# A change to a kernel

A Trainium2 kernel in raw Bass. Each change is traced through the code before it is run; then its result is given, and at the end why.

## The inputs

From the reference program:

~~~python
D_MODEL = 1024
BATCH = 1
SEQ = 512
DEPTH = 1
D_MIX = D_MODEL
ATTN_HEAD_DIM = 64
ATTN_HEADS = (D_MIX // 2) // ATTN_HEAD_DIM
ATTN_KV_HEADS = 2
ATTN_WIDTH = ATTN_HEADS * ATTN_HEAD_DIM
ATTN_KV_WIDTH = ATTN_KV_HEADS * ATTN_HEAD_DIM
WINDOW = 128
BLOCK = 128
ROPE_THETA = 10000.0
GLA_HEADS = 4
GLA_WIDTH = D_MIX - ATTN_WIDTH
GLA_DV = GLA_WIDTH // GLA_HEADS
GLA_DK = GLA_DV // 2
GLA_QK_WIDTH = GLA_HEADS * GLA_DK
GLA_GATE_RANK = 16
GLA_GATE_TAU = 16.0
GLA_CHUNK = 64
D_FF = 2816
PLE_DIM = 256
EPS = 1e-6
IN_SIZES = (ATTN_WIDTH, ATTN_KV_WIDTH, ATTN_KV_WIDTH,
            GLA_QK_WIDTH, GLA_QK_WIDTH, GLA_WIDTH, GLA_GATE_RANK, GLA_WIDTH)
D_IN = sum(IN_SIZES)
DEPTH_2 = 2
CHUNK = 64
Q_BLOCK = 128
ROPE_THETA_2 = 500000.0
ROPE_FRACTION = 4
NORM_EPS = 1e-6
N_MIXERS = 2
DIFF_HEAD_DIM = 64
DIFF_HEADS = D_MODEL // (2 * DIFF_HEAD_DIM)
DIFF_V_DIM = 2 * DIFF_HEAD_DIM
DSA_HEAD_DIM = 64
DSA_HEADS = D_MODEL // DSA_HEAD_DIM
DSA_Q_RANK = D_MODEL // 4
def setup_inputs(seed=0):
    out = dict(first_inputs(seed))
    for name, value in second_inputs(seed + 1).items():
        if name != "x":
            out[name + "_2"] = value
    return out
def setup_inputs(seed=0):
    import zlib
    import numpy as np
    out = dict(_drawn_inputs(seed))
    spreads = {}
    factors = {'q_norm': 7.131,
     'k_norm': 6.378,
     'attn_sinks': 7.237,
     'gla_b_gate': 2.745,
     'ple_gate_norm': 4.716,
     'norm_mix_2': 2.681,
     'norm_mlp_2': 2.733,
     'diff_q_norm_2': 5.074,
     'diff_k_norm_2': 5.011,
     'diff_lam_k1_2': 6.801,
     'diff_subln_2': 4.07,
     'dsa_cq_norm_2': 7.723,
     'dsa_q_norm_2': 8.0,
     'dsa_k_norm_2': 8.0}
    for name, (base, spread) in spreads.items():
        noise = np.random.default_rng([zlib.crc32(name.encode()), seed]).standard_normal(out[name].shape)
        drawn = base * np.exp(spread * noise) if base else spread * noise
        out[name] = __import__('jax').numpy.asarray(drawn.astype(out[name].dtype))
    for name, factor in factors.items():
        out[name] = (out[name] * factor).astype(out[name].dtype)
    return out
~~~

## The kernel

This version passes the check below. Parts that the changes do not touch are left out, as marked.

~~~python
from contextlib import ExitStack
import math
import numpy as np
import concourse.bass as bass
from concourse import mybir
F32 = mybir.dt.float32
F32R = mybir.dt.float32r
BF16 = mybir.dt.bfloat16
I32 = mybir.dt.int32
U8 = mybir.dt.uint8
ALU = mybir.AluOpType
ACT = mybir.ActivationFunctionType
AX = mybir.AxisListType
P = 128
D = 1024
S = 512
KT = D // P
NT = S // P
BC = 256
EPS = 1e-6
BIG = 1e30
HD = 64
# ... lines 23 to 38 left out
def constants():
    c = {}
    p = np.arange(P)
    c["c_ident"] = np.eye(P, dtype=np.float32)
    sel = np.zeros((P, 3, 46), np.float32)
    sel[p, 0, 14 + p // HD] = 1 / HD
    sel[:, 1, 14:16] = 1 / P
    sel[:, 2, 14:16] = 1 / 256
    c["c_sel"] = sel.reshape(P, -1)
    spread = np.zeros((P, KT * P), np.float32)
    spread[np.arange(KT * P) // HD, np.arange(KT * P)] = 1
    c["c_spread"] = spread
    rot = np.zeros((P, P), np.float32)
    for h0 in (0, HD):
        for i in range(32):
            rot[h0 + 32 + i, h0 + i] = -1
            rot[h0 + i, h0 + 32 + i] = 1
    c["c_rot"] = rot
    d = p % HD
    inv1 = np.power(np.float32(10000.0), -(2 * (d % 32)).astype(np.float32) / np.float32(64))
    inv2 = np.power(np.float32(500000.0), -(2 * (d // 4 % 8)).astype(np.float32) / np.float32(16))
    c["c_inv"] = np.stack([inv1, inv2], 1).astype(np.float32)
    c["c_pos"] = np.arange(S, dtype=np.float32)[None]
    qi, kj = p[:, None], np.arange(2 * P)[None]
    rel = kj - P - qi
    band = np.where((rel <= 0) & (rel > -P), 0, -BIG).astype(np.float32)
    first = np.where(kj < P, -BIG, band).astype(np.float32)
    chunk = np.where((qi < 64) & (np.arange(P)[None] >= 64), -BIG, 0).astype(np.float32)
    c["c_mask"] = np.concatenate([first, band, chunk], 1)
# ... lines 68 to 70 left out
    c["c_level"] = np.stack(lev, 1).astype(np.float32).reshape(P, -1)
    half = np.zeros((P, 2, P), np.float32)
# ... lines 73 to 76 left out
def plan():
    at, n = {}, 0
    for name, groups, per in (("ffn1", GROUPS1, 2), ("mix", None, 10), ("wout1", None, 4), ("ffn2", GROUPS1, 2),
                              ("gate", None, 4), ("diff", None, 12), ("wout2", None, 4),
                              ("mlp0", GROUPS2, 1), ("dsa", None, 12), ("wout3", None, 4),
# ... lines 82 to 96 left out
def program(nc, io, out):
    at = plan()
    NB = at["end"]
    ctx = ExitStack()
    with ctx:
        def sb(name, shape, dt=F32):
            return ctx.enter_context(nc.sbuf_tensor(name, shape, dt))
        sems = {}
        def sem(name):
            if name not in sems:
                sems[name] = ctx.enter_context(nc.semaphore(name))
            return sems[name]
        x_res = sb("x_res", [P, KT, S])
        w_raw = sb("w_raw", [P, 2, KT * BC])
        w_hi = sb("w_hi", [P, 2, KT * BC], F32R)
        w_lo = sb("w_lo", [P, 2, KT * BC], F32R)
        base = nc.sbuf_base() if callable(nc.sbuf_base) else nc.sbuf_base
        region = sb("region", [P, 4 * KT + 4, S])
        region_at = base
        KB = KT * S * 4
        def alias(name, shape, dt, offset):
            return nc.alloc_sbuf_tensor_at(name, shape, dt, offset=region_at + offset)
        xg_hi = alias("xg_hi", [P, KT, S], F32R, 0)
        xg_lo = alias("xg_lo", [P, KT, S], F32R, KB)
        h_hi = alias("h_hi", [P, KT, S], F32R, 2 * KB)
        h_lo = alias("h_lo", [P, KT, S], F32R, 3 * KB)
        free_x = alias("free_x", [P, 2 * KT, S], F32, 0)
        free_h = alias("free_h", [P, 2 * KT, S], F32, 2 * KB)
        xg2_hi, xg2_lo, h2_hi, h2_lo, free_x2, free_h2 = h_hi, h_lo, xg_hi, xg_lo, free_h, free_x
        level = alias("level", [P, 8, P], U8, 2 * KB + 14 * S * 4)
        wgu = alias("wgu", [16, 256], F32, 2 * KB + 15 * S * 4)
        rstd = alias("rstd", [P, S], F32, 4 * KB)
        rstd_tok = sb("rstd_tok", [P, NT])
        buf_a = sb("buf_a", [P, 2, S])
        buf_b = sb("buf_b", [P, 2, S])
        buf_c = sb("buf_c", [P, 2, S])
        buf_d_at = nc.sbuf_base() if callable(nc.sbuf_base) else nc.sbuf_base
        buf_d = sb("buf_d", [P, 2, S])
        ssq = alias("ssq", [P, S], F32, 4 * KB + S * 4)
        sq = alias("sq", [P, 2, S], F32, 4 * KB + 2 * S * 4)
        rs_hi = alias("rs_hi", [P, S], F32R, 4 * KB + S * 4)
        rs_lo = nc.alloc_sbuf_tensor_at("rs_lo", [P, S], F32R, offset=buf_d_at)
        rs_wide = buf_d[:, 1, :]
        rs_sq = sb("rs_sq", [P, P])
        cos_t = sb("cos_t", [P, S])
        sin_t = sb("sin_t", [P, S])
        arena_at = nc.sbuf_base() if callable(nc.sbuf_base) else nc.sbuf_base
        arena = sb("arena", [P, 10752])
        p_hi = nc.alloc_sbuf_tensor_at("p_hi", [P, 2, S], F32R, offset=arena_at + 9728 * 4)
        p_lo = nc.alloc_sbuf_tensor_at("p_lo", [P, 2, S], F32R, offset=arena_at)
        kmask = nc.alloc_sbuf_tensor_at("kmask", [P, NT - 1, 2 * S], BF16, offset=arena_at + 8192 * 4)
        gains = sb("gains", [P, G_ROWS])
        gcol = sb("gcol", [P, 8])
        ident = sb("ident", [P, P])
        ident_bf = sb("ident_bf", [P, P], BF16)
        sel = sb("sel", [P, 3, 46])
        spread = sb("spread", [P, KT * P], F32R)
        rot = sb("rot", [P, P])
        inv = sb("inv", [P, 2])
        mask_bf = sb("mask_bf", [P, 5 * P], BF16)
        mean = sb("mean", [P, P])
        eps = sb("eps", [P, 1])
        one = sb("one", [P, 1])
        sm = sb("sm", [P, 96])
        psum = ctx.enter_context(nc.psum_tensor("psum", [P, 8, S], F32))
        bank = [psum[:, i, :] for i in range(8)]
        TILES = {"gq": 5, "gla": 4, "dq": 8, "dk": 8, "sub": 8, "cq": 2, "kx": 1, "sk": 8, "sq": 8}
        def use(name, kind, v=0):
            if name in ("a2", "a3"):
                per = {"_oc": KT, "_hi": 0}.get(kind, KT * NT)
                return sem("pairs" + kind), v + (per if name == "a3" else 0)
            users = {"_hi": ("gla", "sub", "cq"), "_rot": ("gq",), "_sin": ("gq",), "_cos": ("gq",),
                     "_out": ("gq", "gla", "sub", "cq")}.get(kind, tuple(TILES))
            each = {"_rms": lambda n: 1, "_rs": lambda n: 1, "_sq": lambda n: (TILES[n] + 1) // 2,
                    "_msq": lambda n: (TILES[n] + 1) // 2}.get(kind, TILES.get)
            return sem("norm" + kind), v + sum(each(n) for n in users[:users.index(name)])
# ... lines 173 to 179 left out
        def wait_lo(e, c, j=0):
            e.wait_ge(sem("lo_done"), 2 * j + (c + 1))
        def load(e, c, j, src, nk=KT, cols=BC):
            if c >= 2 or not isinstance(j, int):
                e.wait_ge(sem("lo_done"), 2 * j + (c - 1))
            dst = w_raw[:, c % 2, :].rearrange("p (k f) -> p k f", f=BC)[:, 0:nk, 0:cols]
            e.dma_start(dst, src).then_inc(sem(f"landed{c % 2}"), 16)
        def used(c):
            if c == at["dsa"] + 3:
                return 2 * 2 * BC
            return KT * BC
        def hi(e, c, j=0):
            if c >= NB:
                return
            e.wait_ge(sem(f"landed{c % 2}"), 16 * j + 16 * (c // 2 + 1))
# ... lines 195 to 197 left out
            e.activation(w_hi[:, c % 2, 0:n], w_raw[:, c % 2, 0:n], ACT.Copy).then_inc(sem("hi_done"), 1)
        def lo(e, c, j=0):
            if c >= NB:
                return
            e.wait_ge(sem("hi_done"), 2 * j + (c + 1))
            n = used(c)
            e.tensor_tensor(w_lo[:, c % 2, 0:n], w_raw[:, c % 2, 0:n], w_hi[:, c % 2, 0:n].bitcast(F32),
                            ALU.subtract).then_inc(sem("lo_done"), 1)
# ... lines 206 to 259 left out
        GN = {
# ... lines 261 to 292 left out
        def _(sp):
            tok = io["x"].rearrange("a (n p) d -> p (a n) d", p=P)
            xin = arena[:, 0:4096].rearrange("p (n d) -> p n d", n=NT)
            stack = buf_d[:, 0, 0:P]
# ... lines 297 to 314 left out
            for g, name in ((G_QN, "q_norm"), (G_KN, "k_norm"), (G_DQ, "diff_q_norm_2"), (G_DK, "diff_k_norm_2"),
                            (G_SQ, "dsa_q_norm_2"), (G_SK, "dsa_k_norm_2")):
                for half in range(2):
                    n_rows += 1
                    sp.dma_start(stack[g:g + 1, HD * half:HD * half + HD], io[name]).then_inc(sem("gain_rows"), 16)
            for g, names in ((G_LQ, ("diff_lam_q1_2", "diff_lam_q2_2")), (G_LK, ("diff_lam_k1_2", "diff_lam_k2_2"))):
                for half in range(2):
                    n_rows += 1
                    sp.dma_start(stack[g:g + 1, HD * half:HD * half + HD], io[names[half]]).then_inc(sem("gain_rows"), 16)
# ... lines 324 to 328 left out
            sp.dma_start(rot[:], io["c_rot"]).then_inc(sem("const_b"), 16)
            sp.dma_start(inv[:], io["c_inv"]).then_inc(sem("const_b"), 16)
            sp.wait_ge(sem("x_copied"), KT)
            sp.dma_start(arena[:, 0:5 * P], io["c_mask"]).then_inc(sem("const_c"), 16)
            sp.dma_start(arena[0:1, 1024:1536], io["c_pos"]).then_inc(sem("const_c"), 16)
            sp.dma_start(arena[:, 2048:2304], io["c_half"]).then_inc(sem("const_c"), 16)
            sp.dma_start(arena[:, 3072:4096], io["c_spread"]).then_inc(sem("const_c"), 16)
            def ffn(name, groups, wg, wu, wd, skip=0, between=None):
                f0 = 0
                for g, tiles in enumerate(groups):
                    c = at[name, g, "up"]
                    if wg is not None:
                        vg, vu = rows(wg, 0, KT), rows(wu, 0, KT)
# ... lines 342 to 371 left out
            kk, kswap = arena[:, 2048:2560], arena[:, 2560:3072]
            sp.wait_ge(*use("gq", "_out", 5))
            sp.dma_start(kswap[0:HD, :], kk[HD:P, :]).then_inc(sem("kswap"), 16)
            sp.dma_start(kswap[HD:P, :], kk[0:HD, :]).then_inc(sem("kswap"), 16)
# ... lines 376 to 379 left out
            sp.dma_start(arena[0:1, 1024:1536].bitcast(I32), io["positions_2"]).then_inc(sem("p_in"), 16)
            def load_proj():
                c = at["proj"]
                sp.wait_ge(sem("lo_done"), c - 1)
                sp.dma_start(w_raw[:, c % 2, :].rearrange("p (k f) -> p k f", k=2),
                             rows(io["ple_w_proj"][0], 0, 2)).then_inc(sem(f"landed{c % 2}"), 16)
            ffn("ffn2", GROUPS1, io["ffn2_w_gate"][0], io["ffn2_w_up"][0], io["ffn2_w_down"][0], between=load_proj)
            plain("gate", io["ple_w_gate"][0], 4)
            def gather(r, name, z, i):
# ... lines 389 to 391 left out
                for h in range(2):
                    sp.dma_start(buf_a[HD * h:HD * h + HD, r % 2, :],
                                 z[HD * h:HD * h + 16, 4 * i:4 * i + 4, :]).then_inc(packed(r)[0], 16)
            def scatter(r, z, i):
                sp.wait_ge(sem("rope_sum"), r + 1)
                for h in range(2):
                    sp.dma_start(z[HD * h:HD * h + 16, 4 * i:4 * i + 4, :],
                                 buf_b[HD * h:HD * h + HD, r % 2, :]).then_inc(turned_back(r)[0], 16)
# ... lines 400 to 419 left out
            def load2(c, w, cols):
                sp.wait_ge(sem("lo_done"), c - 1)
                sp.dma_start(w_raw[:, c % 2, 0:2 * cols].rearrange("p (k f) -> p k f", k=2),
                             rows(w, 0, 2)).then_inc(sem(f"landed{c % 2}"), 16)
# ... lines 424 to 430 left out
            for h in range(2):
                sp.dma_start(buf_a[HD * h:HD * h + HD, 0, :], qi[HD * h:HD * h + 16, 0:4, :]).then_inc(packed(PACK["qi"])[0], 16)
            sp.wait_ge(*use("kx", "_nrm", 1))
            sp.dma_start(buf_a[0:HD:4, 1, :], ki[0:16, :]).then_inc(packed(PACK["kx"])[0], 16)
            sp.dma_start(ki[HD + 16:P, :], ki[16:HD, :]).then_inc(sem("kswap"), 16)
# ... lines 436 to 438 left out
            for h in range(2):
                sp.dma_start(ki[HD * h:HD * h + 16, :], buf_b[0:HD:4, 1, :]).then_inc(turned_back(PACK["kx"])[0], 16)
# ... lines 441 to 463 left out
        def _(pe):
            def mm(out, lhsT, rhs, start=True, stop=True):
                return pe.matmul(out, lhsT, rhs, start=start, stop=stop)
# ... lines 467 to 488 left out
            def tok_part(c, m, width, per_bank, after=None, a=(xg_hi, xg_lo), mid=None):
                for t in range(NT):
                    dst = two(c, m + t // per_bank)[:, (t % per_bank) * width:(t % per_bank + 1) * width]
# ... lines 492 to 534 left out
            def gn_stat(name, i):
# ... lines 536 to 539 left out
                for j in range(d["pairs"][i].shape[1]):
                    idx = d["tiles"][2 * i + j][2]
                    first, final = 2 * i + j == 0, 2 * i + j == len(d["tiles"]) - 1
                    for n in range(NT):
                        last = mm(bank[4][32 * n:32 * n + 32, 0:P], sel[:, d["sel"], 14 - 2 * idx:46 - 2 * idx],
                                  squares(name, i)[:, j, n * P:(n + 1) * P], first, final)
                last.then_inc(use(name, "_msq")[0], 1)
            def rotate(i):
# ... lines 548 to 550 left out
                mm(bank[4 + i % 2], rot[:], buf_a[:, i % 2, :]).then_inc(use("gq", "_rot")[0], 1)
            def gn_step(name, i, rope=False):
                idx = GN[name]["tiles"][i][2]
                if i == 0:
                    pe.wait_ge(*use(name, "_rs", 1))
                if (name, i) == ("sk", 0):
                    pe.wait_ge(sem("dot_relu"), 24)
                before = use(name, "_nrm", i - 1)
                if before[1] > 0:
                    pe.wait_ge(*before)
                dst = spread_bank(i)
                mm(dst, spread[:, idx * P:(idx + 1) * P], rs_hi[:], True, False)
                mm(dst, spread[:, idx * P:(idx + 1) * P], rs_lo[:], False, True).then_inc(use(name, "_bc")[0], 1)
                if rope and i >= 1:
                    rotate(i - 1)
            def rope_turn(r):
                pe.wait_ge(*packed(r))
                if r:
                    pe.wait_ge(sem("rope_sin"), r)
                mm(bank[5], rot[:], buf_a[:, r % 2, :]).then_inc(sem("rope_rot"), 1)
            pe.wait_ge(sem("const_a"), 16)
            pe.wait_ge(sem("gain_rows"), 16 * 30)
            pe.transpose(bank[7][:, 0:G_ROWS], buf_d[0:G_ROWS, 0, 0:P], ident[0:G_ROWS, 0:G_ROWS]).then_inc(sem("gains_t"), 1)
            pe.wait_ge(sem("x_in"), 16 * NT)
            for k in range(KT):
                if k >= 3:
                    pe.wait_ge(sem("x_copied"), k - 2)
                for n in range(NT):
                    last = pe.transpose(bank[4 + k % 3][:, n * P:(n + 1) * P],
                                        arena[:, n * D + k * P:n * D + (k + 1) * P], ident[:])
                last.then_inc(sem("x_tr"), 1)
            def setup(g):
                if g == 0:
                    return
                pe.wait_ge(sem("const_c"), 64)
                mm(bank[7], mean[0:1, :], arena[0:1, 1024:1536]).then_inc(sem("pos_mm"), 1)
                pe.wait_ge(sem("lam_prod"), 1)
                mm(bank[6][:, 0:1], arena[:, 2048:2176], sm[:, 64:65])
                mm(bank[6][:, 1:2], arena[:, 2176:2304], sm[:, 64:65])
                mm(bank[6][:, 8:16], mean[0:8, :], sm[0:8, 66:74]).then_inc(sem("lam_mm"), 1)
# ... lines 591 to 606 left out
            for m in range(2):
                mm(bank[6 + m], wgu[:, m * P:(m + 1) * P], glr).then_inc(sem("gate_mm"), 1)
# ... lines 609 to 613 left out
            def a1_scores(u):
# ... lines 615 to 617 left out
                for half in range(2):
                    dst = bank[a1_bank(u) + half]
# ... lines 620 to 765 left out
            def embed(g):
# ... lines 767 to 778 left out
                else:
                    pe.wait_ge(sem("emb_ssq"), 7)
                    mm(bank[5], mean[:], emb_sum).then_inc(sem("emb_ms"), 1)
                    pe.wait_ge(sem("pos_f32"), 1)
                    mm(bank[7], mean[0:1, :], pos_row).then_inc(sem("pos_mm"), 1)
# ... lines 784 to 820 left out
            def pairs_attention(name, dsa):
                units = MASK_UNITS if dsa else PAIR_UNITS
                def scores(u):
# ... lines 824 to 837 left out
                    for cc in range(2):
                        dst = bank[2 * (u % 2) + cc]
# ... lines 840 to 861 left out
                def values(u):
# ... lines 863 to 866 left out
                    for J in range(n + 1):
                        for cc in range(2 if dsa else 1):
                            if dsa:
                                dst = bank[6 + u // NT % 2][HD * cc:HD * cc + HD, u % NT * P:(u % NT + 1) * P]
                                v = v2[:, J, (2 * g + cc) * HD:(2 * g + cc + 1) * HD]
                            else:
                                dst, v = bank[6 + g % 2][:, n * P:(n + 1) * P], v2[:, J, g * P:(g + 1) * P]
# ... lines 874 to 995 left out
        def _(act):
# ... lines 997 to 1010 left out
            def ffn(name, groups, p, gated, p_next, between=None, before_down=None):
                stats(p)
                for g, tiles in enumerate(groups):
                    c, h0, s0 = at[name, g, "up"], hcount[0], scount[0]
                    hcount[0] += tiles // 2
                    def gated_pair(j, first=False):
# ... lines 1017 to 1023 left out
                        a(hidden(p)[0][:, bass.ds(2 * j, 2), :], buf_d[:], ACT.Copy).then_inc(sem("h_hi_done"), 1)
                        hi(act, c + 3, j)
                    def square_pair(j, first=False):
                        if first:
                            hi(act, c + 2, j)
                        for s_ in range(2):
                            act.wait_ge(sem("hmul"), 2 * j + (h0 + s_ + 1))
                            a(hidden(p)[0][:, bass.ds(4 * j + 2 * s_, 2), :], buf_d[:], ACT.Copy).then_inc(sem("h_hi_done"), 1)
# ... lines 1032 to 1053 left out
            def gn_square(name, i):
                src = GN[name]["pairs"][i]
                if name != "sub" and use(name, "_msq", i)[1]:
                    act.wait_ge(*use(name, "_msq", i))
                a(squares(name, i)[:, 0:src.shape[1], :], src, ACT.Square).then_inc(use(name, "_sq")[0], 1)
            def gn_rms(name):
                act.wait_ge(*use(name, "_msq", len(GN[name]["pairs"])))
                if use(name, "_rs")[1]:
                    act.wait_ge(*use(name, "_rs"))
                a(rs_sq[:], bank[4][:, 0:P], ACT.Sqrt, bias=eps[:]).then_inc(use(name, "_rms")[0], 1)
            def gn_split(name, dst):
                for i, (z, o, idx, g) in enumerate(GN[name]["tiles"]):
                    act.wait_ge(*use(name, "_nrm", i + 1))
                    a(dst[:, o, :], scaled(name, i), ACT.Copy).then_inc(use(name, "_hi")[0], 1)
            def tables(k):
# ... lines 1069 to 1272 left out
            def up_copies(b, n, dst, done=0, between=None):
                for t in range(n):
# ... lines 1275 to 1278 left out
                    a(dst[:, t, :], pair_bank(b, t), ACT.Copy).then_inc(sem("up_copied") if t < n - 1 else sem("evac"), 1)
# ... lines 1280 to 1325 left out
            for u in range(1, 2 * NT, 2):
# ... lines 1327 to 1329 left out
                a(arena[:, n * D + b * S:n * D + b * S + S], bank[4 + u % 4], ACT.Copy).then_inc(sem("y_copied"), 1)
        @block.vector
        def _(dve):
            chain = [0]
            def link(ins):
                chain[0] += 1
                ins.then_inc(sem("dve_chain"), 1)
                dve.wait_ge(sem("dve_chain"), chain[0])
            def tt(o, x, y, op):
                return dve.tensor_tensor(o, x, y, op)
# ... lines 1340 to 1345 left out
            def fin(p, t):
                dve.wait_ge(sem("xg_hi_done"), 8 * p + t + 1)
                stt(xg(p)[1][:, t, :], x_res[:, t, :], ngain(p, t), xg(p)[0][:, t, :].bitcast(F32),
                    ALU.mult, ALU.subtract).then_inc(sem("xg_done"), 1)
# ... lines 1350 to 1376 left out
            def ffn(name, groups, p, gated, scale, p_next, between=None, before_down=None):
                hid_hi, hid_lo = hidden(p)
                stats(p)
                for g, tiles in enumerate(groups):
                    c, h0, s0 = at[name, g, "up"], hcount[0], scount[0]
                    hcount[0] += tiles // 2
                    def gated_pair(j, first=False):
                        evac_scaled(c, buf_a, j)
                        lo(dve, c + 2, j)
# ... lines 1386 to 1388 left out
                        tt(buf_d[:], buf_b[:], buf_c[:], ALU.mult).then_inc(sem("hmul"), 1)
                        dve.wait_ge(sem("h_hi_done"), j + (h0 + 1))
                        tt(hid_lo[:, bass.ds(2 * j, 2), :], buf_d[:], hid_hi[:, bass.ds(2 * j, 2), :].bitcast(F32),
                           ALU.subtract).then_inc(sem("h_done"), 1)
                        lo(dve, c + 3, j)
                    def square_pair(j, first=False):
                        if first:
                            lo(dve, c + 2, j)
                        for s_ in range(2):
                            evac_scaled(c + s_, buf_b, j)
                            dve.wait_ge(sem("evac"), 2 * j + (c + s_ + 1))
                            stt(buf_d[:], buf_b[:], 0.0, buf_b[:], ALU.max, ALU.mult).then_inc(sem("hmul"), 1)
                            dve.wait_ge(sem("h_hi_done"), 2 * j + (h0 + s_ + 1))
                            ht = bass.ds(4 * j + 2 * s_, 2)
                            tt(hid_lo[:, ht, :], buf_d[:], hid_hi[:, ht, :].bitcast(F32),
                               ALU.subtract).then_inc(sem("h_done"), 1)
                            if s_ or not first:
                                lo(dve, c + 2 + s_, j)
# ... lines 1407 to 1414 left out
                        before_down()
                    c = at[name, g, "down"]
                    for i in range(4):
                        residual(c, i, scale, p_next if g == len(groups) - 1 else None)
                    if between and g < 2:
                        between(g)
            def rs_clear():
                link(dve.memset(rs_wide, 0.0))
            def gn_rsqrt(name):
                dve.wait_ge(*use(name, "_rms", 1))
                link(dve.reciprocal(rs_sq[:], rs_sq[:]))
                for n in range(NT):
                    last = dve.tensor_copy(rs_wide[0:16, n * P:(n + 1) * P], rs_sq[32 * n:32 * n + 16, :])
                link(last)
                link(dve.tensor_copy(rs_hi[:], rs_wide))
                tt(rs_lo[:], rs_wide, rs_hi[:].bitcast(F32), ALU.subtract).then_inc(use(name, "_rs")[0], 1)
            def gn_scale(name, i):
                z, o, idx, g = GN[name]["tiles"][i]
                dve.wait_ge(*use(name, "_bc", i + 1))
                o = scaled(name, i) if isinstance(o, int) else o
                if g is None:
                    ins = tt(o, spread_bank(i), z, ALU.mult)
# ... lines 1437 to 1439 left out
            def gq_out(i, o):
                dve.wait_ge(*use("gq", "_rot", i + 1))
                tt(buf_b[:, i % 2, :], bank[4 + i % 2], sin_t[:], ALU.mult).then_inc(use("gq", "_sin")[0], 1)
                dve.wait_ge(*use("gq", "_sin", i + 1))
                dve.wait_ge(*use("gq", "_cos", i + 1))
                tt(o, buf_b[:, i % 2, :], buf_c[:, i % 2, :], ALU.add).then_inc(use("gq", "_out")[0], 1)
            def gq_rope(part):
                tiles = GN["gq"]["tiles"]
                for i in part:
# ... lines 1449 to 1453 left out
            def rope(r):
# ... lines 1455 to 1457 left out
                tt(buf_b[:, r % 2, :], bank[5], sin_t[:], ALU.mult).then_inc(sem("rope_sin"), 1)
                dve.wait_ge(sem("rope_sin"), r + 1)
                dve.wait_ge(sem("rope_cos"), r + 1)
                tt(buf_b[:, r % 2, :], buf_b[:, r % 2, :], buf_a[:, r % 2, :], ALU.add).then_inc(sem("rope_sum"), 1)
            def gn_split(name, dhi, dlo, rsqrt=True):
                if rsqrt:
                    gn_rsqrt(name)
                tiles = GN[name]["tiles"]
                gn_scale(name, 0)
                for i, (z, o, idx, g) in enumerate(tiles):
# ... lines 1468 to 1472 left out
                    tt(dlo[:, o, :], scaled(name, i), dhi[:, o, :].bitcast(F32), ALU.subtract).then_inc(use(name, "_out")[0], 1)
# ... lines 1474 to 1477 left out
            def angles(k):
                dve.wait_ge(sem("pos_mm"), k + 1)
                ang, turns, r = buf_a[:, 0, :], buf_a[:, 1, :], buf_b[:, 0, :]
                link(ts(ang, bank[7], 1024.0, inv[:, k:k + 1], ALU.mult, ALU.mult))
                link(ts(turns, ang, 1 / TWO_PI, ROUND, ALU.mult, ALU.add))
                link(ts(turns, turns, -ROUND, None, ALU.add))
                left, src = TWO_PI, ang
                for _ in range(3):
                    part = few_bits(left)
                    link(stt(r, turns, -part, src, ALU.mult, ALU.add))
                    left, src = left - part, r
                link(stt(r, turns, -left, r, ALU.mult, ALU.add))
                link(ts(sin_t[:], r, 3.1415925, -3.1415925, ALU.min, ALU.max))
                link(stt(cos_t[:], sin_t[:], -1.0, sin_t[:], ALU.mult, ALU.max))
                ts(cos_t[:], cos_t[:], -1.0, math.pi / 2, ALU.mult, ALU.add).then_inc(sem("angles"), 1)
            def setup(g):
                if g == 1:
                    dve.wait_ge(sem("lam_exp"), 1)
                    link(ts(no_sinks, bank[6][:, 8:16], -1024.0, None, ALU.mult))
                    link(tt(gcol[:, 4:5], sm[:, 75:76], sm[:, 74:75], ALU.subtract))
                    link(ts(gcol[:, 4:5], gcol[:, 4:5], -LAM_INIT, None, ALU.add))
                    angles(0)
                    return
                dve.wait_ge(sem("const_c"), 64)
                dve.wait_ge(sem("const_b"), 16 * 3)
                dve.tensor_copy(spread[:], arena[:, 3072:4096])
                link(dve.tensor_copy(mask_bf[:], arena[:, 0:5 * P]))
                tt(sm[:, 64:65], gains[:, G_LQ:G_LQ + 1], gains[:, G_LK:G_LK + 1], ALU.mult)
                ts(sm[0:8, 66:74], ident[0:8, 0:8], gains[0:8, G_SINK:G_SINK + 1], None, ALU.mult).then_inc(sem("lam_prod"), 1)
            dve.memset(buf_d[:, 0, 0:P], 0.0).then_inc(sem("zeroed"), 1)
            dve.memset(mean[:], 1.0 / D)
            dve.memset(one[:], 1.0)
# ... lines 1510 to 1514 left out
            for i, g in enumerate((G_QN, G_DQ, G_SQ)):
                ts(gcol[:, i:i + 1], gains[:, g:g + 1], HD ** -0.5, None, ALU.mult)
            ts(gcol[:, 3:4], gains[:, G_SUB:G_SUB + 1], 1.0 - LAM_INIT, None, ALU.mult)
            link(dve.tensor_copy(ident_bf[:], ident[:]))
            for t in range(KT):
# ... lines 1520 to 1523 left out
                if t == 3:
                    lo(dve, 0)
            fin(0, KT - 1)
            lo(dve, 1)
            ffn("ffn1", GROUPS1, 0, True, 0.5, 1, between=setup)
            c = at["mix"]
            rs_clear()
            stats(1)
            for i in range(2):
                evac_scaled(c + i, aq[:, 2 * i:2 * i + 2, :])
                lo(dve, c + 2 + i)
            dve.wait_ge(sem("pe_blk"), c + 3)
            tt(ak, two(c + 2, 0), rstd[:], ALU.mult)
# ... lines 1537 to 1539 left out
            lo(dve, c + 4)
            dve.wait_ge(sem("pe_blk"), c + 4)
            tt(glr, two(c + 3, 0)[0:16, :], rstd[0:16, :], ALU.mult).then_inc(sem("evac"), 1)
            lo(dve, c + 5)
# ... lines 1544 to 1546 left out
            lo(dve, c + 6)
# ... lines 1548 to 1556 left out
            link(tt(buf_b[:], buf_b[:], buf_c[:], ALU.subtract))
# ... lines 1558 to 1564 left out
            lo(dve, c + 7)
# ... lines 1566 to 1568 left out
            def gla_args(l):
                b = blocks(cum, l)
                ref = b[:, :, 0, LEVELS[l] - 1:LEVELS[l]].to_broadcast([P, S // LEVELS[l], LEVELS[l]])
                tt(blocks(flat(kl[l]), l)[:, :, 0, :], ref, b[:, :, 0, :], ALU.subtract)
                tt(odd(ql[l], l), b[:, :, 1, :], ref, ALU.subtract).then_inc(sem("gla_d"), 1)
            def gla_keys(l):
                dve.wait_ge(sem("gla_e"), (2, 4, 5, 8, 9, 10, 11)[FORMED.index(l)])
                ke = blocks(flat(kl[l]), l)[:, :, 0, :]
                tt(ke, ke, blocks(flat(gk), l)[:, :, 0, :], ALU.mult).then_inc(sem("gla_k"), 1)
# ... lines 1578 to 1594 left out
            tt(gkx.rearrange("p m (t s) -> p (m t) s", s=P), c4.rearrange("p m t s -> p (m t) s")[:, :, P - 1:P].to_broadcast([P, 2 * NT, P]),
               c4.rearrange("p m t s -> p (m t) s"), ALU.subtract).then_inc(sem("gla_d"), 1)
# ... lines 1597 to 1606 left out
            tt(gkx, gkx, gk, ALU.mult).then_inc(sem("gla_kx"), 1)
            def a1_max(h):
# ... lines 1609 to 1616 left out
                tt(sm[:, so + 12:so + 16].rearrange("p (a b) -> p a b", b=2), low, sink, ALU.subtract).then_inc(sem("a1_m"), 1)
            def a1_norm(h):
# ... lines 1619 to 1623 left out
                tt(pv, pv, sm[:, so + 8:so + 12].unsqueeze(2).to_broadcast([P, 4, 2 * P]), ALU.mult).then_inc(sem("a1_prob"), 1)
            def a1_lo(t):
                dve.wait_ge(sem("a1_hi"), t + 1)
                tt(h_lo[:, t, :], bank[6 + t % 2], h_hi[:, t, :].bitcast(F32), ALU.subtract).then_inc(sem("a1_out"), 1)
# ... lines 1628 to 1634 left out
            def gla_diagonal(hp):
                dve.wait_ge(sem("gla_s"), hp + 1)
                own = acc_at.rearrange("p (h m i) q -> p h m i q", h=2, m=2)[:, :, hp, :, :]
                for half in range(2):
                    last = tt(own[:, half, :, :], bank[2 * hp + half].rearrange("p (i q) -> p i q", q=P),
# ... lines 1640 to 1675 left out
            for h in range(4):
                dve.wait_ge(sem("gla_pv"), h + 1)
                if h % 2:
                    dve.wait_ge(*use("gla", "_sq", h // 2 + 1))
                stt(gla_o[:, h, :], bank[4 + h], gains[:, G_GLA:G_GLA + 1], gog[:, h, :], ALU.mult, ALU.mult).then_inc(sem("gla_oc"), 1)
            rs_clear()
            rs_clear()
            gn_split("gla", h_hi, h_lo)
            for i in range(4):
                residual(at["wout1"], i, 1.0, 2)
            def p_split():
                dve.wait_ge(sem("p_hi"), 1)
                dve.tensor_tensor(p_lo[:], psum[:, 6:8, :], p_hi[:].bitcast(F32), ALU.subtract).then_inc(sem("p_lo"), 1)
            def embed(g):
                if g == 0:
                    lo(dve, at["proj"] + 2)
                    dve.wait_ge(sem("p_in"), 32)
                    dve.tensor_copy(pos_row, arena[0:1, 1024:1536].bitcast(I32)).then_inc(sem("pos_f32"), 1)
                else:
                    angles(1)
                    dve.wait_ge(sem("emb_rms"), 1)
                    link(dve.reciprocal(emb_rms, emb_rms))
                    for t in range(KT):
                        last = stt(emb[:, t, :], emb[:, t, :], gains[:, G_PLE + t:G_PLE + t + 1], emb_rms, ALU.mult, ALU.mult)
                    link(last)
# ... lines 1701 to 1703 left out
            for i in range(4):
# ... lines 1705 to 1707 left out
                link(tt(ei, ei, si, ALU.mult))
                for t in (2 * i, 2 * i + 1):
                    tt(x_res[:, t, :], x_res[:, t, :], emb[:, t, :], ALU.add).then_inc(sem("ple_x"), 1)
                lo(dve, c + 2 + i)
                for t in (2 * i, 2 * i + 1):
                    fin(4, t)
            c = at["diff"]
            rs_clear()
            stats(4)
            for i in range(4):
                evac_scaled(c + i, q2[:, 2 * i:2 * i + 2, :])
                lo(dve, c + 2 + i)
            gn_rsqrt("dq")
            dve.wait_ge(sem("tables"), 2)
            for i in range(4):
                evac_scaled(c + 4 + i, k2[:, 2 * i:2 * i + 2, :])
                lo(dve, c + 6 + i)
# ... lines 1725 to 1729 left out
            for i in range(4):
                evac_tok(c + 8 + i, v2, i * BC)
                lo(dve, c + 10 + i)
# ... lines 1733 to 1736 left out
            def pairs_attention(name, dsa, between=None):
                units = MASK_UNITS if dsa else PAIR_UNITS
# ... lines 1739 to 1743 left out
                def norm(u):
                    w, so = (units[u][1] + 1) * P, 8 * (u % 4)
                    dve.wait_ge(*use(name, "_exp", u + 1))
                    link(dve.reciprocal(sm[:, so + 4:so + 6], sm[:, so + 2:so + 4]))
                    p0, p1 = (free_x2[:, 2 * (u % 3) + cc, 0:w] for cc in range(2))
                    if dsa:
                        ts(p0, p0, sm[:, so + 4:so + 5], None, ALU.mult)
                        ts(p1, p1, sm[:, so + 5:so + 6], None, ALU.mult).then_inc(use(name, "_prob")[0], 1)
                    else:
                        d = free_x2[:, 6 + u % 2, 0:w]
                        ts(p0, p0, sm[:, so + 4:so + 5], None, ALU.mult)
                        link(tt(sm[:, so + 5:so + 6], sm[:, so + 5:so + 6], gcol[:, 4:5], ALU.mult))
# ... lines 1756 to 1758 left out
                def out_tile(g):
                    dve.wait_ge(*use(name, "_hi", g + 1))
                    n, g0 = g // 2, 4 * (g % 2)
                    part = slice(n * P, (n + 1) * P)
                    tt(h2_lo[:, g0:g0 + 4, part], bank[6 + g % 2].rearrange("p (a q) -> p a q", q=P),
                       h2_hi[:, g0:g0 + 4, part].bitcast(F32), ALU.subtract).then_inc(use(name, "_oc")[0], 1)
                smax(0)
                smax(1)
                for u, (g, n) in enumerate(units):
# ... lines 1768 to 1770 left out
                    if dsa and u % NT == 1 and u > NT:
# ... lines 1772 to 1774 left out
                if dsa:
                    out_tile(KT - 1)
            pairs_attention("a2", False)
            gn_split("sub", h2_hi, h2_lo)
            for i in range(4):
                residual(at["wout2"], i, 1.0, 5)
            ffn("mlp0", GROUPS2, 5, False, 1.0, 6)
            c = at["dsa"]
            rs_clear()
            stats(6)
            def index_sum(n, between=None):
                w = (n + 1) * P
                sc = index_score[n][:, 0:w]
                for hh in range(8):
                    u = 8 * (n - 1) + hh
# ... lines 1790 to 1798 left out
                link(tt(sc[:, n * P:], sc[:, n * P:], chunk_mask, ALU.add))
            def take(n, part):
                sc = index_score[n][:, 0:(n + 1) * P]
                for j in part:
# ... lines 1803 to 1811 left out
            lo(dve, c + 2)
            evac_scaled(c + 1, k2[:, 0:2, :])
            gn_rsqrt("cq")
            lo(dve, c + 3)
            gn_split("cq", cq_hi, cq_lo, rsqrt=False)
            evac_scaled(c + 2, kw.unsqueeze(1), ms=(0,))
            lo(dve, c + 4)
            gn_rsqrt("kx")
            lo(dve, c + 5)
            gn_scale("kx", 0)
            dve.wait_ge(sem("widx_t"), 1)
            dve.tensor_scalar(widx, bank[7].rearrange("p (n f) -> p n f", f=P)[:, :, HD:HD + 8],
                              (8 ** -0.5) * (HD ** -0.5), None, ALU.mult).then_inc(sem("widx_read"), 1)
# ... lines 1825 to 1827 left out
            lo(dve, c + 6)
# ... lines 1829 to 1831 left out
            lo(dve, c + 7)
# ... lines 1833 to 1835 left out
            lo(dve, c + 8)
            take(1, range(9, 11))
            index_sum(3)
            take(1, range(11, 16))
            mask(1)
            gn_rsqrt("sk")
            lo(dve, c + 9)
            for i in range(4):
                if i == 3:
                    lo(dve, c + 10)
                gn_scale("sk", 2 * i)
                gn_scale("sk", 2 * i + 1)
                take(2, (2 * i, 2 * i + 1))
            gn_rsqrt("sq")
            for i in range(2):
                rope(PACK["sk"] + i)
                take(2, (8 + 2 * i, 9 + 2 * i))
            gn_scale("sq", 0)
            gn_scale("sq", 1)
            lo(dve, c + 11)
            take(2, (12,))
            for i in (2, 4):
                gn_scale("sq", i)
                gn_scale("sq", i + 1)
                take(2, ((13, 14), (15,))[i // 2 - 1])
            mask(2)
            gn_scale("sq", 6)
            gn_scale("sq", 7)
            rope(PACK["sq"])
            take(3, (0,))
            lo(dve, c + 12)
            rope(PACK["sq"] + 1)
            take(3, range(1, 7))
            lo(dve, c + 13)
            def top(u):
                if u <= 8:
                    take(3, (7 + u,))
                if u == 8:
                    mask(3)
            pairs_attention("a3", True, between=top)
            for i in range(4):
                residual(at["wout3"], i, 1.0, 7)
            ffn("mlp1", GROUPS2, 7, False, 1.0, None)
            for u in range(0, 2 * NT, 2):
                dve.wait_ge(sem("y_tr"), u + 1)
                if u:
                    dve.wait_ge(sem("y_copied"), u)
                n = u // 2
                dve.tensor_copy(arena[:, n * D:n * D + S], bank[4 + u % 4]).then_inc(sem("y_copied"), 1)
        @block.gpsimd
        def _(pool):
            def add_squares(ready, done, r0, d0, dst):
                for t in range(1, KT):
                    pool.wait_ge(sem(ready), r0 + t + 1)
                    if t == 1:
                        ins = pool.tensor_tensor(dst, sq[:, 0, :], sq[:, 1, :], ALU.add)
                    else:
                        pool.wait_ge(sem(done), d0 + t - 1)
                        ins = pool.tensor_tensor(dst, dst, sq[:, t % 2, :], ALU.add)
# ... lines 1895 to 1903 left out
            def pack_cos(r):
                pool.wait_ge(sem("rope_rot"), r + 1)
                pool.tensor_tensor(buf_a[:, r % 2, :], buf_a[:, r % 2, :], cos_t[:], ALU.mult).then_inc(sem("rope_cos"), 1)
# ... lines 1907 to 1929 left out
            fin(4)
            pool.wait_ge(sem("tables"), 2)
            for r in range(4):
                pack_cos(r)
            fin(5)
            fin(6)
            for r in range(4, 10):
                pack_cos(r)
            fin(7)
INPUTS = ["x", "p", "ffn1_norm", "ffn1_w_gate", "ffn1_w_up", "ffn1_w_down", "mix_norm", "w_in", "q_norm", "k_norm",
          "attn_sinks", "gla_w_gate_up", "gla_b_gate", "gla_out_norm", "w_out", "ffn2_norm", "ffn2_w_gate", "ffn2_w_up",
          "ffn2_w_down", "ple_gate_norm", "ple_w_gate", "ple_w_proj", "ple_norm", "positions_2", "norm_mix_2",
          "norm_mlp_2", "mlp_w1_2", "mlp_w2_2", "diff_w_in_2", "diff_q_norm_2", "diff_k_norm_2", "diff_lam_q1_2",
          "diff_lam_k1_2", "diff_lam_q2_2", "diff_lam_k2_2", "diff_subln_2", "diff_w_out_2", "dsa_w_in_2",
          "dsa_cq_norm_2", "dsa_w_uq_2", "dsa_w_uq_idx_2", "dsa_q_norm_2", "dsa_k_norm_2", "dsa_w_out_2"]
def kernel(**inputs):
# ... lines 1946 to 1948 left out
    arrays, io = {}, {}
    given = {name: np.ascontiguousarray(inputs[name]) for name in INPUTS}
    for name, a in {**given, **constants()}.items():
        arrays["in_" + name] = a
        io[name] = nc.dram_tensor("in_" + name, a.shape, mybir.dt.from_np(a.dtype), kind="ExternalInput").ap()
# ... lines 1954 to 1957 left out
~~~

## The check

Each version is built for the chip and then run in the instruction-level simulator with its race detector on. The run must end, and the outputs must be finite and agree with the reference within bounds. A version can fail by a data race, a semaphore race, a deadlock, NaN or inf, wrong values, a read of memory that it has not written, or a refusal by the build. The simulator fills memory that was never written with NaN and refuses most reads of bytes that still belong to an earlier tile.

## Change 1, to the kernel above

~~~diff
--- before.py
+++ after.py
@@ -46,7 +46,8 @@
     sel[:, 2, 14:16] = 1 / 256
     c["c_sel"] = sel.reshape(P, -1)
     spread = np.zeros((P, KT * P), np.float32)
-    spread[np.arange(KT * P) // HD, np.arange(KT * P)] = 1
+    for n in range(NT):
+        spread[32 * n + np.arange(KT * P) // HD, np.arange(KT * P)] = 1
     c["c_spread"] = spread
     rot = np.zeros((P, P), np.float32)
     for h0 in (0, HD):
@@ -130,13 +131,9 @@
         buf_a = sb("buf_a", [P, 2, S])
         buf_b = sb("buf_b", [P, 2, S])
         buf_c = sb("buf_c", [P, 2, S])
-        buf_d_at = nc.sbuf_base() if callable(nc.sbuf_base) else nc.sbuf_base
         buf_d = sb("buf_d", [P, 2, S])
         ssq = alias("ssq", [P, S], F32, 4 * KB + S * 4)
         sq = alias("sq", [P, 2, S], F32, 4 * KB + 2 * S * 4)
-        rs_hi = alias("rs_hi", [P, S], F32R, 4 * KB + S * 4)
-        rs_lo = nc.alloc_sbuf_tensor_at("rs_lo", [P, S], F32R, offset=buf_d_at)
-        rs_wide = buf_d[:, 1, :]
         rs_sq = sb("rs_sq", [P, P])
         cos_t = sb("cos_t", [P, S])
         sin_t = sb("sin_t", [P, S])
@@ -150,7 +147,7 @@
         ident = sb("ident", [P, P])
         ident_bf = sb("ident_bf", [P, P], BF16)
         sel = sb("sel", [P, 3, 46])
-        spread = sb("spread", [P, KT * P], F32R)
+        spread = sb("spread", [P, KT * P])
         rot = sb("rot", [P, P])
         inv = sb("inv", [P, 2])
         mask_bf = sb("mask_bf", [P, 5 * P], BF16)
@@ -332,7 +329,7 @@
             sp.dma_start(arena[:, 0:5 * P], io["c_mask"]).then_inc(sem("const_c"), 16)
             sp.dma_start(arena[0:1, 1024:1536], io["c_pos"]).then_inc(sem("const_c"), 16)
             sp.dma_start(arena[:, 2048:2304], io["c_half"]).then_inc(sem("const_c"), 16)
-            sp.dma_start(arena[:, 3072:4096], io["c_spread"]).then_inc(sem("const_c"), 16)
+            sp.dma_start(spread[:], io["c_spread"]).then_inc(sem("const_c"), 16)
             def ffn(name, groups, wg, wu, wd, skip=0, between=None):
                 f0 = 0
                 for g, tiles in enumerate(groups):
@@ -559,8 +556,10 @@
                 if before[1] > 0:
                     pe.wait_ge(*before)
                 dst = spread_bank(i)
-                mm(dst, spread[:, idx * P:(idx + 1) * P], rs_hi[:], True, False)
-                mm(dst, spread[:, idx * P:(idx + 1) * P], rs_lo[:], False, True).then_inc(use(name, "_bc")[0], 1)
+                for n in range(NT):
+                    part = slice(32 * n, 32 * n + 32)
+                    last = mm(dst[:, n * P:(n + 1) * P], spread[part, idx * P:(idx + 1) * P], rs_sq[part, :])
+                last.then_inc(use(name, "_bc")[0], 1)
                 if rope and i >= 1:
                     rotate(i - 1)
             def rope_turn(r):
@@ -1058,8 +1057,8 @@
                 a(squares(name, i)[:, 0:src.shape[1], :], src, ACT.Square).then_inc(use(name, "_sq")[0], 1)
             def gn_rms(name):
                 act.wait_ge(*use(name, "_msq", len(GN[name]["pairs"])))
-                if use(name, "_rs")[1]:
-                    act.wait_ge(*use(name, "_rs"))
+                if use(name, "_bc")[1]:
+                    act.wait_ge(*use(name, "_bc"))
                 a(rs_sq[:], bank[4][:, 0:P], ACT.Sqrt, bias=eps[:]).then_inc(use(name, "_rms")[0], 1)
             def gn_split(name, dst):
                 for i, (z, o, idx, g) in enumerate(GN[name]["tiles"]):
@@ -1418,16 +1417,9 @@
                         residual(c, i, scale, p_next if g == len(groups) - 1 else None)
                     if between and g < 2:
                         between(g)
-            def rs_clear():
-                link(dve.memset(rs_wide, 0.0))
             def gn_rsqrt(name):
                 dve.wait_ge(*use(name, "_rms", 1))
-                link(dve.reciprocal(rs_sq[:], rs_sq[:]))
-                for n in range(NT):
-                    last = dve.tensor_copy(rs_wide[0:16, n * P:(n + 1) * P], rs_sq[32 * n:32 * n + 16, :])
-                link(last)
-                link(dve.tensor_copy(rs_hi[:], rs_wide))
-                tt(rs_lo[:], rs_wide, rs_hi[:].bitcast(F32), ALU.subtract).then_inc(use(name, "_rs")[0], 1)
+                dve.reciprocal(rs_sq[:], rs_sq[:]).then_inc(use(name, "_rs")[0], 1)
             def gn_scale(name, i):
                 z, o, idx, g = GN[name]["tiles"][i]
                 dve.wait_ge(*use(name, "_bc", i + 1))
@@ -1500,7 +1492,6 @@
                     return
                 dve.wait_ge(sem("const_c"), 64)
                 dve.wait_ge(sem("const_b"), 16 * 3)
-                dve.tensor_copy(spread[:], arena[:, 3072:4096])
                 link(dve.tensor_copy(mask_bf[:], arena[:, 0:5 * P]))
                 tt(sm[:, 64:65], gains[:, G_LQ:G_LQ + 1], gains[:, G_LK:G_LK + 1], ALU.mult)
                 ts(sm[0:8, 66:74], ident[0:8, 0:8], gains[0:8, G_SINK:G_SINK + 1], None, ALU.mult).then_inc(sem("lam_prod"), 1)
@@ -1527,7 +1518,6 @@
             lo(dve, 1)
             ffn("ffn1", GROUPS1, 0, True, 0.5, 1, between=setup)
             c = at["mix"]
-            rs_clear()
             stats(1)
             for i in range(2):
                 evac_scaled(c + i, aq[:, 2 * i:2 * i + 2, :])
@@ -1678,8 +1668,6 @@
                 if h % 2:
                     dve.wait_ge(*use("gla", "_sq", h // 2 + 1))
                 stt(gla_o[:, h, :], bank[4 + h], gains[:, G_GLA:G_GLA + 1], gog[:, h, :], ALU.mult, ALU.mult).then_inc(sem("gla_oc"), 1)
-            rs_clear()
-            rs_clear()
             gn_split("gla", h_hi, h_lo)
             for i in range(4):
                 residual(at["wout1"], i, 1.0, 2)
@@ -1712,7 +1700,6 @@
                 for t in (2 * i, 2 * i + 1):
                     fin(4, t)
             c = at["diff"]
-            rs_clear()
             stats(4)
             for i in range(4):
                 evac_scaled(c + i, q2[:, 2 * i:2 * i + 2, :])
@@ -1780,7 +1767,6 @@
                 residual(at["wout2"], i, 1.0, 5)
             ffn("mlp0", GROUPS2, 5, False, 1.0, 6)
             c = at["dsa"]
-            rs_clear()
             stats(6)
             def index_sum(n, between=None):
                 w = (n + 1) * P
~~~

### Trace

1. The hunks in order.
- `c_spread`: rows 0..15 of ones become four copies, at rows 32n..32n+15.
- Allocations: `buf_d_at`, `rs_hi`, `rs_lo` and `rs_wide` go; `spread` becomes F32.
- `sp` queue: `c_spread` goes straight to `spread[:]`, not to `arena[:, 3072:4096]`; `const_c` still gets 16.
- `gn_step`: two K=128 F32R matmuls into the whole of `dst` become four F32 matmuls, K=32, each into `dst[:, n*P:(n+1)*P]`; one `_bc` increment on the last.
- `gn_rms`: the wait on previous `_rs` becomes a wait on previous `_bc`.
- `gn_rsqrt`: only the reciprocal of `rs_sq` remains, incrementing `_rs`. `rs_clear` and its five calls go.
- `setup(0)` on `dve`: the copy into `spread` goes.

2. Does every removed name lose all its users? `rs_hi` and `rs_lo` were read in `gn_step` and written in `gn_rsqrt`; both are rewritten. `rs_wide` was used in `rs_clear` and `gn_rsqrt`, both edited. Nothing printed reads them. Space shrinks or stays: the dropped tensors were aliases, and `spread` remains 4 bytes per element. This closes.

3. Who writes `spread`, and is it ready for PE? The constant is shaped [128, 1024] F32, as is the tile. The four `const_c` DMAs are mask, pos, half and spread: 4 x 16 = 64. PE waits `pe.wait_ge(sem("const_c"), 64)` in `setup`, and `dve` waits the same 64. The full count includes the spread DMA, so the data has landed before the first `gn_step`, in the later mixer. The first writer is now the DMA alone, since the `dve` copy is gone. This closes.

4. Are the values in `rs_sq` right for the new product? `gn_stat` writes `bank[4][32*n:32*n+32, 0:P]` with `sel[..., 14-2*idx:46-2*idx]`, exactly 32 columns. For idx=0 the columns are 14..45, so output rows 0 and 1 receive the sums; for idx=7 they are 0..31, so rows 14 and 15 do. All 32 rows of each quadrant are written, the rest with zeros. `gn_rms` makes sqrt(0 + eps) = 1e-3 there and the reciprocal makes 1000, finite.

5. Tile idx=3, n=2: `spread[64:96, 384:512]` has ones at rows 64 + 6 for columns 384..447 and 64 + 7 for 448..511. The rhs is `rs_sq[64:96, :]`, rows 70 and 71 holding tile 3's two halves of block n=2. The product fills `dst[:, 256:384]`. Rows 16..31 of each block have zero weights, and 0 x 1000 = 0. Output is 128 x 128 per n, covering columns 0..511 for n=0..3. The values agree with the old broadcast. Each matmul starts and stops alone, so `has_written` cleared by the next start loses nothing: data is not cleared. No wrong value arises from the arithmetic.

6. Are operands legal? lhsT is [32, 128] at partitions 32n, rhs is [32, 128] at the same partitions, both F32 in SBUF. Starts are 0, 32, 64, 96, the row tile positions that the Trainium skill's page "TensorE: Matmul & The Clock Gate" names. Output starts at PSUM partition 0. Each is legal alone.

7. Is `rs_sq` ordered? Write by ACT, `_rms` increment; `gn_rsqrt` waits `_rms` and increments `_rs`; PE at i == 0 waits `use(name, "_rs", 1)`; the last matmul of each tile increments `_bc`. The next `gn_rms` waits the sum of earlier tiles: gq 0 (no wait), gla 5, dq 9, dk 17, sub 25, cq 33, kx 35, sk 36, sq 44. The final `_bc` of the preceding name follows all its reads, since matmuls complete in program order. So overwriting is safe. The reciprocal is in place with no same-engine reader behind it; the next `dve` consumer, `gn_scale`, waits `_bc`, which follows `_rs`.

8. Can the new ACT wait form a cycle? For kx, the statistics need `kw`, which `dve` evacuates after `gn_split("cq", ...)`; cq's two broadcasts are done before that, so 35 is met. For sub and gla the preceding name is long finished. For dk (needs 17) and sq (needs 44), ACT's order around `gn_rms` and PE's order are in lines left out. `gn_rsqrt("sq")` stands after all eight `gn_scale("sk", ...)` on `dve`, so `dve` does not need sq's rms before sk's broadcasts. Whether ACT holds a `hi` behind the wait that `dve` or PE needs first cannot be settled. No deadlock is shown.

9. Removed `rs_clear` links: `link` only raises a local `chain` count and waits for it, so the remaining counts are consistent. Reads of evacuated tiles in `gn_scale` come after `_sq`, `_msq`, `_rms`, `_rs`, `_bc`, a full chain. This closes.

10. What do the four new matmuls do beside each other? For i=0 PE issues n=0 on row group 0..31, n=1 on 32..63, n=2 on 64..95, n=3 on 96..127, with no wait between them. All write the same `dst`, which is one bank of 512 fp32, at all four partition quadrants; only the columns differ (0..127, 128..255, 256..383, 384..511). The row groups do not overlap, so the array may run them concurrently.

11. Does completion order save it? Matmuls end in program order, but the same page gives starts about 4 ns apart for distinct row tiles, with durations far longer, so writes overlap. The Trainium skill's page "PSUM — Partial Sum Buffer" states that different row tiles cannot access the same bank at the same time, that software must synchronise them, and that two such writes into one bank and quadrant raise `PSUM_COLLISION`, from 4 fp32 columns up. Here each has 128 columns. Disjoint columns do not help, as the conflict is by bank and quadrant.

12. Does anything printed separate them? Within the n loop there is no `wait_ge`, and only the last carries an increment. The old pair used all 128 rows, one row group, and so could not meet this. `gn_stat` uses four column tiles at `bank[4][32*n:...]`, different quadrants, which is allowed. The per-half score code writes `bank[a1_bank(u) + half]` and `bank[2 * (u % 2) + cc]`, separate banks. The suspicion stands.

13. Weighing: data, counts, legality and `rs_sq` reuse hold. The fault met first is in the first `gn_step("gq", 0)`: four row tiles write one PSUM bank unordered. It is present in every `gn_step`. The unseen ACT order at dk and sq is a lesser, possible deadlock, and comes later. The remaining doubt is whether the simulator reports conflicts between two PE row tiles; if it does not, the results would match the reference. The forecast is a PSUM bank conflict.

Verdict before the run: it fails with a data race (chance of passing: 40 in 100).

### Result

The version failed with a data race.

~~~text
PsumBankConflict: PSUM bank conflict (core 0): PE WRITE(psum) and the earlier PE WRITE(psum) both use PSUM bank 6, partitions 0-31, and nothing orders them: the earlier instruction is PE instruction #2010 and engine PE is only synchronized with PE instructions through #1937. PSUM collision: two Tensor Engine matmuls from different row tiles (stationary operands at SBUF partitions 0 and 32, tiling mode 32x128) write the same PSUM bank quadrant (partitions 0-127 and 0-127) without ordering. The PE array runs different row tiles of one tiling mode concurrently; on trn2 this is NRT error 1004 (PSUM_COLLISION) at 4 or more fp32 columns per matmul and silently wrong sums at 1-2 columns.
Prior Instruction I-2278 :  PE Matmult wait:S[norm_rs]>=1 out=[dt.float32@psum_set+3072:[[4096, 128], [1, 128]]] in=[dt.float32@rs_sq_set:[[128, 32], [1, 128]], dt.float32@spread_set:[[1024, 32], [1, 128]]] start_tensor_calc=True stop_tensor_calc=True tile_size=(32, 128) tile_position=(0, 0) 
Current Instruction I-2279 :  PE Matmult out=[dt.float32@psum_set+3200:[[4096, 128], [1, 128]]] in=[dt.float32@rs_sq_set+4096:[[128, 32], [1, 128]], dt.float32@spread_set+32768:[[1024, 32], [1, 128]]] start_tensor_calc=True stop_tensor_calc=True tile_size=(32, 128) tile_position=(32, 0) 
~~~

## Trying a fix

Steps 10 to 12 found it. The prior instruction, I-2278 at tile_position (0, 0), and the current one, I-2279 at (32, 0), are n=0 and n=1 of gq's first tile, both in bank 6. One repair is to make each row tile wait for the previous one's completion.

~~~diff
--- before.py
+++ after.py
@@ -547,4 +547,5 @@
                     pe.wait_ge(*use("gq", "_sin", i - 1))
                 mm(bank[4 + i % 2], rot[:], buf_a[:, i % 2, :]).then_inc(use("gq", "_rot")[0], 1)
+            row_turns = [0]
             def gn_step(name, i, rope=False):
                 idx = GN[name]["tiles"][i][2]
@@ -560,4 +561,8 @@
                     part = slice(32 * n, 32 * n + 32)
                     last = mm(dst[:, n * P:(n + 1) * P], spread[part, idx * P:(idx + 1) * P], rs_sq[part, :])
+                    if n < NT - 1:
+                        row_turns[0] += 1
+                        last.then_inc(sem("row_turn"), 1)
+                        pe.wait_ge(sem("row_turn"), row_turns[0])
                 last.then_inc(use(name, "_bc")[0], 1)
                 if rope and i >= 1:
~~~

Each of the first three row tiles signals completion and PE waits before issuing the next, so no two write the bank together; the last still raises `_bc`. The new semaphore ends at 3 x 52 = 156, with every increment after the wait before it. The next tile likely uses the other bank. The remaining risk is the wait on `_bc` in `gn_rms` at dk and sq, whose surrounding ACT order is left out and could deadlock. Chance of passing: 77 in 100.

The patched version passed the check.

The run confirms the patch, and with it the `_bc` wait in `gn_rms`, the K=32 F32 products and the direct load of `spread`; it was not run on a chip. The patch cures the fault: all four row tiles share a bank, so none of the three waits is surplus. It gives up their overlap. The total of 156 and the remark on the next tile's bank rest on left-out lines. No other printed place needs the mend.

## Why change 1 failed

The rule is in the message and in the Trainium skill's page "PSUM — Partial Sum Buffer": different row tiles of one tiling mode may not write one bank and quadrant at the same time. Before the change, both matmuls of `gn_step` took all 128 partitions of `spread`, a single row tile, which protected them. The fault is real on a chip: the page measured error 1004 for such writes at 4 or more fp32 columns.

The trace in hindsight. Steps 10 and 11 decided it.

Step 12 is false in "The old pair used all 128 rows, one row group": 128 rows are four 32-row groups, forming one row tile. The conclusion drawn from it holds.

The first result settles the doubt of step 13: the checker does report two PE row tiles in one bank. The patched version keeps the `_bc` wait and passed, so step 8's possible deadlock at dk and sq did not occur. Its outputs agreed with the reference within bounds, which bears out the arithmetic of steps 4 and 5. Step 12's score banks rest partly on left-out lines.

To carry over. When a matmul is split into slices of the contraction partitions that fall in different row tiles, check that no two of them write the same PSUM bank and quadrant with nothing that orders one after the other's completion, even at disjoint columns.
